# A change to a kernel

A Trainium2 kernel in raw Bass for eight cores. Each change is traced through the code before it is run; then its result is given, and at the end why.

## The inputs

From the reference program:

~~~python
D_MODEL = 1024
BATCH = 4
SEQ = 4096
DEPTH = 1
GRID_W = 64
NA_HEADS = 8
NA_HEAD_DIM = 64
NA_WIDTH = NA_HEADS * NA_HEAD_DIM
NA_WIN_ROWS = 8
NA_WIN_COLS = 16
F_GROUPS = 4
F_GROUP_DIM = 128
F_WIDTH = F_GROUPS * F_GROUP_DIM
MEM_TOKENS = 256
MEM_HEADS = 4
MEM_HEAD_DIM = 128
MEM_WIDTH = MEM_HEADS * MEM_HEAD_DIM
N_BRANCHES = 3
D_FF = 4 * D_MODEL
IN_WIDTH = 3 * NA_WIDTH + F_WIDTH + MEM_WIDTH + N_BRANCHES * D_MODEL
EPS = 1e-6
NEG_INF = -1e30
def setup_inputs(seed: int = 0) -> dict:
    key = jax.random.key(seed)
    ks = jax.random.split(key, 20)
    f32 = jnp.float32
    def w(k, shape, fan_in):
        return jax.random.normal(k, shape, f32) * (fan_in ** -0.5)
    def gain(k, n):
        return 1.0 + 0.02 * jax.random.normal(k, (n,), f32)
    return {
        "x": jax.random.normal(ks[0], (BATCH, SEQ, D_MODEL), f32),
        "mem": jax.random.normal(ks[1], (BATCH, MEM_TOKENS, D_MODEL), f32),
        "norm1_g": gain(ks[2], D_MODEL),
        "w_in": w(ks[3], (D_MODEL, IN_WIDTH), D_MODEL),
        "b_gate": 0.01 * jax.random.normal(ks[4], (N_BRANCHES * D_MODEL,), f32),
        "na_q_g": gain(ks[5], NA_HEAD_DIM),
        "na_k_g": gain(ks[6], NA_HEAD_DIM),
        "na_rpb": 0.1 * jax.random.normal(ks[7], (NA_HEADS, 2 * NA_WIN_ROWS - 1, 2 * NA_WIN_COLS - 1), f32),
        "w_na_o": w(ks[8], (NA_WIDTH, D_MODEL), NA_WIDTH),
        "w_f": w(ks[9], (F_WIDTH, D_MODEL), F_WIDTH),
        "mem_norm_g": gain(ks[10], D_MODEL),
        "w_mem_kv": w(ks[11], (D_MODEL, 2 * MEM_WIDTH), D_MODEL),
        "mem_q_g": gain(ks[12], MEM_HEAD_DIM),
        "mem_k_g": gain(ks[13], MEM_HEAD_DIM),
        "w_mem_o": w(ks[14], (MEM_WIDTH, D_MODEL), MEM_WIDTH),
        "w_out": w(ks[15], (D_MODEL, D_MODEL), D_MODEL),
        "norm2_g": gain(ks[16], D_MODEL),
        "w_ff1": w(ks[17], (D_MODEL, D_FF), D_MODEL),
        "w_ff2": w(ks[18], (D_FF, D_MODEL), D_FF),
    }
~~~

## The kernel

This version passes the check below. Parts that the changes do not touch are left out, as marked.

~~~python
from contextlib import ExitStack
import numpy as np
import ml_dtypes
import concourse.bass as bass
import concourse.mybir as mybir
from concourse.bass_utils import run_bass_kernel_spmd
F32 = mybir.dt.float32
BF16 = mybir.dt.bfloat16
AF = mybir.ActivationFunctionType
ALU = mybir.AluOpType
EPS = 1e-6
NEG = -1e30
D = 1024
SEQ = 4096
NOWN = 2048
NFR = 18
NA_NCH = 13
def na_band(tl):
    if tl < 2:
        return 0, 4, 4 * tl
    return tl - 2, 5, 8
V_G1, V_G2, V_GM, V_BG, V_QG, V_KG, V_MQG, V_MKG = 0, 8, 16, 24, 48, 49, 50, 51
NVEC = 64
NBLK = 17
MEM_BLK = 5
def _mixed(*lists):
    return [it for its in zip(*lists) for it in its]
def _tb(kind, tb):
    return [(kind, tb, hp) for hp in range(4)]
def _vt(t0, n=4):
    return [("v", t, 0) for t in range(t0, t0 + n)]
ITEMS = (_vt(0) + _tb("k", 0) + _tb("q", 0) + _mixed(_vt(4), _tb("k", 1), _tb("q", 1))
         + [("mk", 0, 0), ("mv", 0, 0), ("mk", 0, 2), ("mv", 1, 0)] + _mixed(_vt(8), _tb("k", 2), _tb("q", 2))
         + _mixed(_tb("q", 3)[:3], _tb("k", 3)[:3], _vt(12, 3)) + [("q", 3, 3), ("k", 3, 3), ("k", 4, 0), ("v", 15, 0), ("k", 4, 2)]
         + _vt(16, 2))
NORMED = [i for i, it in enumerate(ITEMS) if it[0] in ("k", "q", "mk")]
UNIT = {i: u for u, i in enumerate(NORMED)}
NU1 = len(NORMED)
LAST_MEM = ITEMS.index(("mv", 1, 0))
LAST_Q = ITEMS.index(("q", 3, 3))
SLOTS = [("f", i) for i in range(30)] + [("q", 0), ("f", 30), ("q", 1), ("f", 31)]
SUMS_AFTER = {0: 1, 5: 2, 9: 3, 13: 4, 17: 5, 21: 6, 24: 7, 26: 8, 28: 9, 31: 10, 34: 11, 37: 12, 40: 13, 43: 14, 46: 15, 49: 16}
SQ_AFTER = {3: 2, 7: 3, 10: 4, **{i: n + 1 for i, n in SUMS_AFTER.items() if 4 <= n < NBLK - 1}}
CAST_AFTER = {1: 1, 6: 2}
WU_AFTER, QZ_AFTER = (34, 41), 53
def h_block(n):
    return n if n < MEM_BLK else n - 1
def is_pair(it):
    return it[0] == "mk" or (it[0] == "k" and it[1] == 4)
BIAS_AT = len(ITEMS) - 4
def blocks_needed(it):
    kind, a, b = it
    if kind in ("mk", "mv"):
        return MEM_BLK + 1
    last = a // 2 if kind == "v" else min(2 * a + 1, 8)
    return (last if last < MEM_BLK else last + 1) + 1
SB = [0]
for _n in range(64):
    SB.append(SB[-1] + (na_band(_n % 16)[1] + 1) // 2)
SCORE_BANKS, OUT_BANKS = (0, 1, 2, 7), (3, 4)
H0, H1 = slice(0, 64), slice(64, 128)
HT_OFF = 0
R1_OFF = 32768
KT_OFF, VA_OFF, QT_OFF = R1_OFF, R1_OFF + 9216, R1_OFF + 18576
KM_OFF, VM_OFF = R1_OFF + 26768, R1_OFF + 27792
W0 = R1_OFF + 28816
ARENA = W0 + 43008
def build():
    nc = bass.Bass("TRN2", target_bir_lowering=False)
    def dram(n, s, d, kind="ExternalInput"):
        return nc.dram_tensor(n, s, d, kind=kind).ap()
# ... lines 72 to 82 left out
    vecs_d = dram("vecs", [128, NVEC], F32)
    nab_d = dram("nabias", [4, 128, 2 * NA_NCH, 128], F32)
    tab_d = dram("ftab", [128, 32, 128], BF16)
    cst_d = dram("consts", [128, 4, 128], BF16)
# ... lines 87 to 89 left out
    def wview(w):
        return w.rearrange("(k p) c -> p k c", p=128)
    st = ExitStack()
    with st:
        def sb(n, s, d):
            return st.enter_context(nc.sbuf_tensor(n, s, d))
        def sem(n):
            return st.enter_context(nc.semaphore(n))
        ar = sb("arena", [128, ARENA], BF16)
        def reg(off, n):
            return ar[:, off:off + n]
        def regf(off, n):
            return ar[:, off:off + 2 * n].bitcast(F32)
        cst = sb("cst", [128, 4, 128], BF16)
# ... lines 104 to 107 left out
        ps = [st.enter_context(nc.psum_tensor("ps%d" % i, [128, 512], F32)) for i in range(8)]
        psb = [p[:].bitcast(BF16) for p in ps]
        ident, blk64, ones, row_dft = cst[:, 0, :], cst[:, 1, :], cst[:, 2, :], cst[:, 3, :]
        HT = reg(HT_OFF, 32768).rearrange("p (k t) -> p k t", k=8)
        KT = reg(KT_OFF, 9216).rearrange("p (h t) -> p h t", h=4)
        Va = reg(VA_OFF, NFR * 520).rearrange("p (f h e) -> p f h e", f=NFR, h=8)
        QT = reg(QT_OFF, 8192).rearrange("p (h t) -> p h t", h=4)
        kmT = reg(KM_OFF, 1024).rearrange("p (h t) -> p h t", h=4)
        vm = reg(VM_OFF, 1024).rearrange("p (c d) -> p c d", c=2)
        xb = [regf(W0 + 4096 * i, 2048) for i in range(3)]
        sq = [reg(W0 + 12288 + 2048 * i, 2048) for i in range(2)]
        hm = reg(W0 + 16384, 2048).rearrange("p (k t) -> p k t", k=8)
        rs = [regf(W0 + 18432 + 512 * i, 256) for i in range(2)]
        hsq = [reg(W0 + 19456 + 512 * i, 512) for i in range(2)]
        tf = [regf(W0 + 20480 + 1024 * i, 512) for i in range(2)]
        wkv = reg(W0 + 22528, 8192).rearrange("p (k c) -> p k c", k=8)
        wqkv = [reg(W0 + 30720 + 4096 * i, 4096).rearrange("p (k c) -> p k c", k=8) for i in range(3)]
        oT = reg(W0, 8192).rearrange("p (k t) -> p k t", k=4)
        PTr = [reg(W0 + 8192 + 1280 * i, 1280) for i in range(2)]
        PTm = [reg(W0 + 10752 + 1280 * i, 1280) for i in range(3)]
        Ur = [reg(W0 + 14592 + 512 * i, 512) for i in range(2)]
        Xr = [reg(W0 + 20480 + 512 * i, 512) for i in range(4)]
        wu = reg(W0 + 22528, 4096).rearrange("p (k c) -> p k c", k=8)
        wuf = regf(W0 + 26624, 2048).rearrange("p (k c) -> p k c", k=4)
        nab = [reg(o, 3328).rearrange("p (c q) -> p c q", c=26) for o in (W0 + 26624, W0 + 15616)]
        qzf = [reg(W0 + 30720 + 4096 * i, 4096) for i in range(2)]
        qzz = [q.rearrange("p (t h q) -> p t h q", t=16, h=2) for q in qzf]
        upper = HT[:, :, 2048:4096]
        XT = upper.rearrange("p k (j e) -> p k j e", j=4)
        ftab = reg(W0 + 38912, 4096).rearrange("p (j n) -> p j n", j=32)
        wmq = reg(QT_OFF, 4096).rearrange("p (k c) -> p k c", k=8)
        mtq = [regf(QT_OFF + 4096 + 1024 * i, 512) for i in range(3)]
        omT = reg(W0 + 8192, 8192).rearrange("p (k t) -> p k t", k=4)
        mqb = [reg(W0 + 18944 + 512 * i, 512) for i in range(2)]
        pt = [reg(W0 + 25600 + 512 * i, 512) for i in range(4)]
        msq = [reg(W0 + 27648 + 512 * i, 512) for i in range(2)]
        mtf = [regf(W0 + 28672 + 1024 * i, 512) for i in range(4)]
        Z = reg(W0 + 16384, 8192).rearrange("p (m t) -> p m t", m=4)
        wg = [reg(R1_OFF + 4096 * i, 4096) for i in range(2)]
        gws = [b[:, 0:3072].rearrange("p (b k c) -> p b k c", b=3, k=8) for b in wg]
        wos = [b[:, 3072:4096].rearrange("p (b k c) -> p b k c", b=2, k=4) for b in wg]
        Wf2 = reg(R1_OFF + 8192, 4096).rearrange("p (m c) -> p m c", m=4)
        wf = reg(R1_OFF + 12288, 4096).rearrange("p (g c) -> p g c", g=4)
        cwf = reg(R1_OFF + 16384, 11 * 128).rearrange("p (n c) -> p n c", n=11)
        wout = reg(R1_OFF + 12288, 8192).rearrange("p (k c) -> p k c", k=8)
        tmpf = [regf(R1_OFF + 20480 + 1024 * i, 512) for i in range(6)]
        mT = upper
        x1 = [regf(W0 + 8192 * ((tb + 3) % 4), 4096).rearrange("p (k t) -> p k t", k=8) for tb in range(4)]
        nsq = [reg(R1_OFF + 8192 + 512 * i, 512) for i in range(4)]
        nrs = [regf(R1_OFF + 10240 + 1024 * i, 512) for i in range(2)]
        h2T = HT[:, :, 0:2048]
        ffw = [W0 + 32768, R1_OFF]
        w1s = [reg(o, 4096).rearrange("p (k c) -> p k c", k=8) for o in ffw]
        w2s = [reg(o + 4096, 4096).rearrange("p (k c) -> p k c", k=4) for o in ffw]
        aTs = [upper[:, 4 * i:4 * i + 4, :] for i in range(2)]
        WORDER = ((2, 0), (1, 1), (0, 0))
        wst = [regf(o, 4096).rearrange("p (k c) -> p k c", k=8) for o in (W0 + 22528, QT_OFF)]
        def h_rows(k, r0, n):
            return HT[:, k, r0 * 64:(r0 + n) * 64]
        d_cst = sem("d_cst")
        d_x = [sem("d_x%d" % i) for i in range(3)]
        d_xa = sem("d_xa")
        d_wa, d_wb = [sem("d_wa%d" % i) for i in range(3)], [sem("d_wb%d" % i) for i in range(3)]
        v_cw, a_cw = sem("v_cw"), sem("a_cw")
        d_wkv, d_wu = sem("d_wkv"), sem("d_wu")
        a_warm = sem("a_warm")
        v_vec2, v_one = sem("v_vec2"), sem("v_one")
        a_sq, p_ss, a_ln, a_rs, v_h = sem("a_sq"), sem("p_ss"), sem("a_ln"), sem("a_rs"), sem("v_h")
        p_it, v_it = sem("p_it"), sem("v_it")
        f_sq, f_s, f_ln, f_ex = sem("f_sq"), sem("f_s"), sem("f_ln"), sem("f_ex")
        v_wu, g_qz, v_qz = sem("v_wu"), sem("g_qz"), sem("v_qz")
        d_nab, a_nab = [sem("d_nab%d" % i) for i in range(2)], sem("a_nab")
        p_s, a_e, v_pm, p_o = sem("p_s"), sem("a_e"), sem("v_pm"), sem("p_o")
        v_r, v_on, p_ot, a_ot = sem("v_r"), sem("v_on"), sem("p_ot"), sem("a_ot")
        p_u, v_u, p_x, a_x = sem("p_u"), sem("v_u"), sem("p_x"), sem("a_x")
        d_xo = [sem("d_xo%d" % i) for i in range(4)]
        d_xt, d_tab, p_z, az, vz = sem("d_xt"), sem("d_tab"), sem("p_z"), sem("a_z"), sem("v_z")
        d_wmq, p_mq, v_mq = sem("d_wmq"), sem("p_mq"), sem("v_mq")
        m_cp, m_sq, m_s, m_ln, m_ex = sem("m_cp"), sem("m_sq"), sem("m_s"), sem("m_ln"), sem("m_ex")
        p_ms, a_me, p_mo, p_md = sem("p_ms"), sem("a_me"), sem("p_mo"), sem("p_md")
        a_ml, a_mx, v_mo = sem("a_ml"), sem("a_mx"), sem("v_mo")
        d_wf, d_cwf, p_wf, v_wf = sem("d_wf"), sem("d_cwf"), sem("p_wf"), sem("v_wf")
        d_wg, d_wout = [sem("d_wg%d" % i) for i in range(2)], sem("d_wout")
# ... lines 191 to 196 left out
        FOLD = {0: [(0, 0), (1, 1)], 1: [(2, 2), (3, 3)], 2: [(0, 4), (1, 5), (2, 6), (3, 7)], 3: [(1, 8), (2, 9), (3, 10)]}
        FOLD_FIRST, FOLD_AT = {16: (1,), 18: (5,), 19: (7,)}, {15: (0,), 16: (2,), 17: (3, 4), 18: (6,)}
        FOLD_BANK = (5, 5, 5, 6, 5, 6, 5, 6)
        ZUSE = [(0, 0, "a"), (1, 0, "v"), (2, 64, "v"), (2, 0, "v"), (3, 64, "a")]
        RING = (0, 1, 5, 6, 2, 3, 7, 4)
        def z_bank(q):
            return ps[RING[q % 8]]
        def query_bank(i):
            return ps[i - 2 if i in (2, 3) else 5]
        def score_bank(m, c):
            return ps[(2, 7)[c] if m == 0 else c]
        BR = (0, 2, 1)
        def gate_banks(idx):
            return ps[RING[(2 * idx + 4) % 8]], ps[RING[(2 * idx + 5) % 8]]
        def z_taken(e, q):
            b, i = q // 5, q % 5
            if ZUSE[i][2] == "a":
                e.wait_ge(az, 2 * b + (1 if i == 0 else 2))
            else:
                e.wait_ge(vz, 3 * b + i)
        def sync_prog(e):
            def load_wa(n):
                wi, stage = WORDER[n]
                e.dma_start(out=wst[stage][:, 0:4, :], in_=wqkv_d[wi][:, 0:4, :]).then_inc(d_wa[wi], 16)
            def load_wb(n):
                wi, stage = WORDER[n]
                e.dma_start(out=wst[stage][:, 4:8, :], in_=wqkv_d[wi][:, 4:8, :]).then_inc(d_wb[wi], 16)
            def load_block(n):
                src = memt_d if n == MEM_BLK else xt_d[h_block(n)]
                e.dma_start(out=xb[n % 3], in_=src).then_inc(d_x[n % 3], 16)
# ... lines 227 to 248 left out
            for n in range(3, NBLK):
                e.wait_ge(v_h, 8 * (n - 2))
                load_block(n)
            e.wait_ge(p_it, len(ITEMS))
            e.dma_start(out=ftab, in_=tab_d).then_inc(d_tab, 16)
            for i in range(32):
# ... lines 255 to 264 left out
            def load_x(tb):
                for h in range(2):
                    e.dma_start(out=x1[tb][:, :, h * 256:(h + 1) * 256], in_=xt_d[2 * tb + h].rearrange("p (k t) -> p k t", k=8)).then_inc(d_xr[tb], 16)
# ... lines 268 to 272 left out
            for i in range(32):
                tb, d = i // 8, i % 8
                if d % 2 == 1 and i < 30:
                    e.wait_ge(v_f2, 7 * 32 + i + 1)
                    e.dma_start(out=y[tb, :, d - 1:d + 1, :], in_=x1[tb][:, d - 1:d + 1, :]).then_inc(d_y, 16)
                elif i >= 30:
                    e.wait_ge(v_f2, 7 * 32 + i + 1)
                    e.dma_start(out=y[tb, :, d, :], in_=x1[tb][:, d, :]).then_inc(d_y, 16)
            e.wait_ge(d_y, 17 * 16)
        def gpsimd_prog(e):
            def square(i):
                if i == 0:
                    e.wait_ge(v_pm, 48)
                e.wait_ge(m_cp, i + 1)
                if i >= 2:
                    e.wait_ge(m_s, i - 1)
                e.tensor_tensor(out=msq[i % 2], in0=mtq[i % 3], in1=mtq[i % 3], op=ALU.mult).then_inc(m_sq, 1)
            e.wait_ge(v_cw, 3)
            e.wait_ge(a_cw, 3)
            e.dma_start(out=wkv, in_=wview(w_mem_kv)).then_inc(d_wkv, 16)
            e.wait_ge(p_it, LAST_MEM + 1)
            e.dma_start(out=wuf, in_=wu_d[:, 0:4, :]).then_inc(d_wu, 16)
            e.wait_ge(v_wu, 4)
            e.dma_start(out=wuf, in_=wu_d[:, 4:8, :]).then_inc(d_wu, 16)
            e.wait_ge(v_wu, 8)
            e.dma_start(out=nab[0], in_=nab_d[0]).then_inc(d_nab[0], 16)
            e.wait_ge(p_it, LAST_Q + 1)
            e.memset(qzf[0].bitcast(F32), 0.0).then_inc(g_qz, 1)
            e.wait_ge(p_it, len(ITEMS))
            e.memset(qzf[1].bitcast(F32), 0.0).then_inc(g_qz, 1)
            for hp in range(1, 4):
                if hp == 1:
                    e.wait_ge(v_it, len(ITEMS))
                    e.wait_ge(v_h, 8 * NBLK)
                else:
                    e.wait_ge(v_pm, 16 * (hp - 1))
                e.dma_start(out=nab[hp % 2], in_=nab_d[hp]).then_inc(d_nab[hp % 2], 16)
            e.wait_ge(v_qz, 8)
            e.dma_start(out=wmq, in_=wmq_d).then_inc(d_wmq, 16)
            for i in range(3):
                square(i)
            e.wait_ge(p_o, 64)
            e.dma_start(out=wf, in_=w_f.rearrange("(g p) c -> p g c", p=128)).then_inc(d_wf, 16)
            for dc in range(2):
                e.dma_start(out=wg[dc], in_=wg_d[dc]).then_inc(d_wg[dc], 16)
            for i in range(3, 16):
                square(i)
            e.wait_ge(p_z, 20)
            e.dma_start(out=w1s[0], in_=w1_d[0]).then_inc(d_w1[0], 16)
            e.dma_start(out=w2s[0], in_=w2_d[0]).then_inc(d_w2[0], 16)
# ... lines 323 to 336 left out
        def wait_bank_read(e, g):
            grp, i = g // 48, g % 48
            if i < 16:
                e.wait_ge(a_rl, 16 * grp + i + 1)
            else:
                e.wait_ge(v_f2, 32 * grp + i - 16 + 1)
        def ff_bank(g):
            return ps[RING[(g + 6) % 8]]
        def out_bank(w):
            return ps[RING[(4 + w % 6) % 8]]
        def sums_bank(tb):
            return ps[RING[2 + tb % 2]]
        def merged_mul(idx):
            return (idx // 3) * 5 + (1, 2, 4)[idx % 3]
        def tensor_prog(e):
            def token_sums(n):
# ... lines 353 to 359 left out
                for k in range(8):
                    if n == 0 and k == 4:
                        e.wait_ge(a_sq, 2)
                    ins = e.matmul(out, lhsT=ones, rhs=sq[n % 2][:, k * 256:(k + 1) * 256], start=(k == 0), stop=(k == 7))
                ins.then_inc(p_ss, 1)
            def head_sums(i):
                u = UNIT[i]
                if u >= 2:
                    e.wait_ge(f_ln, u - 1)
                e.wait_ge(f_sq, u + 1)
                mat = ones if ITEMS[i][0] == "mk" else blk64
                e.matmul(ps[5 + u % 2][:], lhsT=mat, rhs=hsq[u % 2], start=True, stop=True).then_inc(f_s, 1)
            def project(i):
                kind, a, b = it = ITEMS[i]
                out = ps[i % 5][:]
                if i >= 5:
                    e.wait_ge(v_it, i - 4)
                if i > 0:
                    e.wait_ge(v_h, 8 * blocks_needed(it))
# ... lines 379 to 385 left out
                if is_pair(it):
                    for n in (b, b + 1):
                        half = out[:, (n - b) * 256:(n - b) * 256 + 256]
                        for k in range(8):
                            if kind == "mk":
                                ins = e.matmul(half, lhsT=wkv[:, k, n * 128:(n + 1) * 128], rhs=hm[:, k, :], start=(k == 0), stop=(k == 7))
                            else:
                                ins = e.matmul(half, lhsT=wqkv[1][:, k, n * 128:(n + 1) * 128], rhs=h_rows(k, 32, 4), start=(k == 0), stop=(k == 7))
                    ins.then_inc(p_it, 1)
                    return
                for k in range(8):
# ... lines 397 to 400 left out
                    if kind == "v":
                        ins = e.matmul(out, lhsT=h_rows(k, 2 * a, 2), rhs=wqkv[2][:, k, :], start=(k == 0), stop=(k == 7))
                    elif kind == "mv":
                        ins = e.matmul(out, lhsT=hm[:, k, a * 128:(a + 1) * 128], rhs=wkv[:, k, 512:1024], start=(k == 0), stop=(k == 7))
                    else:
                        w = wqkv["qkv".index(kind)][:, k, b * 128:(b + 1) * 128]
                        ins = e.matmul(out, lhsT=w, rhs=h_rows(k, 8 * a, 8), start=(k == 0), stop=(k == 7))
                ins.then_inc(p_it, 1)
            e.wait_ge(d_cst, 32)
            token_sums(0)
            for i in range(len(ITEMS)):
                project(i)
                if i - 1 in UNIT:
# ... lines 414 to 416 left out
            def slot_in(t, half):
                kind, i = SLOTS[t]
                out = ps[5 + t % 2][:]
                if half == 0 and t >= 2:
                    was, n = SLOTS[t - 2]
                    if was == "f":
                        e.wait_ge(a_x, n + 1)
                    else:
                        e.wait_ge(m_ln, n + 1)
                if kind == "q" and half == 0:
                    e.wait_ge(d_wmq, 16)
                for k in range(4 * half, 4 * half + 4):
# ... lines 429 to 434 left out
            def slot_out(t):
                kind, i = SLOTS[t]
                out = ps[5 + t % 2][:]
                if kind == "f":
                    e.wait_ge(v_u, i + 1)
                    e.matmul(out, lhsT=row_dft, rhs=Ur[i % 2], start=True, stop=True).then_inc(p_x, 1)
                else:
                    e.wait_ge(m_sq, i + 1)
                    e.matmul(out, lhsT=ones, rhs=msq[i % 2], start=True, stop=True).then_inc(m_s, 1)
            def scores(n):
                hp, tl = n // 16, n % 16
                b0, nb, voff = na_band(tl)
                if tl == 0:
                    e.wait_ge(v_qz, 2 * hp + 2)
                for j in range(nb):
                    use = SB[n] + j // 2
                    if j % 2 == 0 and use >= 4:
                        e.wait_ge(a_e, use - 3)
                    f = b0 + j
                    ins = e.matmul(ps[SCORE_BANKS[use % 4]][:, (j % 2) * 256:(j % 2) * 256 + 256], lhsT=KT[:, hp, f * 128:(f + 1) * 128],
                                   rhs=qzz[hp % 2][:, tl].rearrange("p h q -> p (h q)"), start=True, stop=True)
                    if j % 2 == 1 or j == nb - 1:
                        ins.then_inc(p_s, 1)
            def outputs(n):
                hp, tl, par = n // 16, n % 16, n % 2
                b0, nb, voff = na_band(tl)
                e.wait_ge(v_pm, n + 1)
                if n >= 2:
                    e.wait_ge(a_ot, n - 1)
                for hh in range(2):
                    for j in range(nb):
                        ins = e.matmul(ps[OUT_BANKS[par]][:, hh * 65:(hh + 1) * 65], lhsT=PTm[n % 3][:, j * 256 + hh * 128:j * 256 + (hh + 1) * 128],
                                       rhs=Va[:, b0 + j, 2 * hp + hh, :], start=(j == 0), stop=(j == nb - 1))
                ins.then_inc(p_o, 1)
            def turn_outputs(n):
                par = n % 2
                e.wait_ge(v_on, n + 1)
                e.transpose(out=psb[OUT_BANKS[par]][:, 512:640], in_=onb[par][:], identity=ident).then_inc(p_ot, 1)
            def query_projection(i):
                h, tb = i // 4, i % 4
                if i in (2, 3):
                    e.wait_ge(a_e, 179 + i)
                elif i == 4:
                    e.wait_ge(m_ln, 2)
                else:
                    e.wait_ge(m_cp, i)
                for k in range(8):
                    ins = e.matmul(query_bank(i)[:], lhsT=wmq[:, k, h * 128:(h + 1) * 128], rhs=h_rows(k, 8 * tb, 8), start=(k == 0), stop=(k == 7))
                ins.then_inc(p_mq, 1)
            def fold_wf(q):
# ... lines 485 to 488 left out
                if q == 0:
                    e.wait_ge(m_cp, 16)
                elif q == 3:
                    e.wait_ge(m_ln, 16)
                else:
                    e.wait_ge(v_wf, q if q < 3 else q - 1)
                for n, (g, i) in enumerate(FOLD[m]):
                    ins = e.matmul(ps[FOLD_BANK[q]][:], lhsT=cwf[:, i, :], rhs=wf[:, g, half * 512:(half + 1) * 512], start=(n == 0), stop=(n == len(FOLD[m]) - 1))
                ins.then_inc(p_wf, 1)
            e.wait_ge(f_ln, NU1)
            e.wait_ge(v_h, 8 * NBLK)
            e.wait_ge(v_wu, 8)
            slot_in(0, 0)
            slot_in(0, 1)
            e.wait_ge(v_it, len(ITEMS))
            e.wait_ge(a_ln, NBLK)
            for s in range(68):
# ... lines 506 to 511 left out
                if s in (64, 65):
                    query_projection(s - 62)
                if s % 2 == 0 and s // 2 < 34 and SLOTS[s // 2][0] == "f":
                    slot_out(s // 2)
                if 3 <= s < 67:
# ... lines 517 to 519 left out
            def column_dft(q):
# ... lines 521 to 542 left out
                ins.then_inc(p_z, 1)
            e.wait_ge(a_e, SB[64])
            for i in range(2, 20):
                if 3 <= i < 15:
# ... lines 547 to 549 left out
                if 3 <= i < 17:
# ... lines 551 to 555 left out
                    e.wait_ge(m_sq, u + 1)
                    e.matmul(ps[6][:], lhsT=ones, rhs=msq[u % 2], start=True, stop=True).then_inc(m_s, 1)
                if i == 19:
                    column_dft(0)
# ... lines 560 to 574 left out
                if 2 <= i < 18:
# ... lines 576 to 581 left out
                    for c in range(2):
                        e.matmul(score_bank(m, c)[:], lhsT=kmT[:, h, c * 128:(c + 1) * 128], rhs=mqb[m % 2], start=True, stop=True).then_inc(p_ms, 1)
                for q in FOLD_AT.get(i, ()):
                    fold_wf(q)
# ... lines 586 to 616 left out
            def norm_sums(w):
                tb, d = w // 8, w % 8
                if d == 0 and tb >= 2:
                    e.wait_ge(n_ln, tb - 1)
                elif w == 0:
                    e.wait_ge(a_g, 96)
                elif w == 8:
                    e.wait_ge(v_m, 160)
                e.wait_ge(n_sq, w + 1)
                e.matmul(sums_bank(tb)[:], lhsT=ones, rhs=nsq[w % 4], start=(d == 0), stop=(d == 7)).then_inc(n_s, 1)
# ... lines 627 to 673 left out
        def scalar_prog(e):
            def token_squares(n):
                if n == 0:
                    e.wait_ge(d_xa, 16)
                    e.activation(out=sq[0][:, 0:1024], in_=xb[0][:, 0:1024], func=AF.Square).then_inc(a_sq, 1)
                    e.wait_ge(d_x[0], 16)
                    e.activation(out=sq[0][:, 1024:2048], in_=xb[0][:, 1024:2048], func=AF.Square).then_inc(a_sq, 1)
                    return
                e.wait_ge(d_x[n % 3], 16 * (n // 3 + 1))
                if n >= 2:
                    e.wait_ge(p_ss, n - 1)
                e.activation(out=sq[n % 2], in_=xb[n % 3], func=AF.Square).then_inc(a_sq, 1)
            def token_rstd(n):
                e.wait_ge(p_ss, n + 1)
                if n >= 2:
                    e.wait_ge(v_h, 8 * (n - 1))
                r = rs[n % 2]
                e.activation(out=r, in_=ps[7][:, (n % 2) * 256:(n % 2) * 256 + 256], func=AF.Ln, scale=1.0 / D, bias=EPS).then_inc(a_ln, 1)
                e.wait_ge(a_ln, n + 1)
                e.activation(out=r, in_=r, func=AF.Exp, scale=-0.5).then_inc(a_rs, 1)
            def head_squares(i):
                u = UNIT[i]
                e.wait_ge(p_it, i + 1)
                if u >= 2:
                    e.wait_ge(f_s, u - 1)
                e.activation(out=hsq[u % 2], in_=ps[i % 5][:], func=AF.Square).then_inc(f_sq, 1)
            def head_rstd(i):
                u, t = UNIT[i], tf[UNIT[i] % 2]
                inv = 1.0 / 128 if ITEMS[i][0] == "mk" else 1.0 / 64
                e.wait_ge(f_s, u + 1)
                if u >= 2:
                    e.wait_ge(v_it, NORMED[u - 2] + 1)
                e.activation(out=t, in_=ps[5 + u % 2][:], func=AF.Ln, scale=inv, bias=EPS).then_inc(f_ln, 1)
                e.wait_ge(f_ln, u + 1)
                e.activation(out=t, in_=t, func=AF.Exp, scale=-0.5).then_inc(f_ex, 1)
            def cast_w(n):
                wi, stage = WORDER[n]
                e.wait_ge(d_wb[wi], 16)
                e.activation(out=wqkv[wi][:, 4:8, :], in_=wst[stage][:, 4:8, :], func=AF.Copy).then_inc(a_cw, 1)
            def bias_exp(hp, piece):
                if piece == 0:
                    e.wait_ge(d_nab[hp % 2], 16 * (hp // 2 + 1))
                c = slice(*((0, 7), (7, 14), (14, 20), (20, 26))[piece])
                e.activation(out=nab[hp % 2][:, c, :], in_=nab[hp % 2][:, c, :], func=AF.Exp).then_inc(a_nab, 1)
            e.dma_start(out=cst[:], in_=cst_d).then_inc(d_cst, 16)
            e.dma_start(out=vec[:], in_=vecs_d).then_inc(d_cst, 16)
# ... lines 720 to 738 left out
            def query_ln(u):
                t1 = mtf[u % 2]
                if u >= 2:
                    e.wait_ge(v_mq, u - 1)
                e.wait_ge(m_s, u + 1)
                e.activation(out=t1, in_=ps[5 if u < 2 else 6][:], func=AF.Ln, scale=1.0 / 128, bias=EPS).then_inc(m_ln, 1)
            def query_rstd(u):
                t1 = mtf[u % 2]
                e.wait_ge(m_ln, u + 1)
                e.activation(out=t1, in_=t1, func=AF.Exp, scale=-0.5).then_inc(m_ex, 1)
            for s in range(68):
                if s == 62:
                    query_ln(0)
                if s >= 4:
                    n = s - 4
                    hp, tl, par = n // 16, n % 16, n % 2
                    e.wait_ge(p_ot, n + 1)
                    e.activation(out=oT[:, hp, tl * 128:(tl + 1) * 128], in_=psb[OUT_BANKS[par]][:, 512:640], func=AF.Copy).then_inc(a_ot, 1)
                if s < 64:
                    n, tl, par = s, s % 16, s % 2
# ... lines 759 to 761 left out
                    for bi in range((nb + 1) // 2):
                        use = SB[n] + bi
                        ncol = min(512, (nb - 2 * bi) * 256)
                        e.wait_ge(p_s, use + 1)
                        e.activation(out=PTr[par][:, bi * 512:bi * 512 + ncol], in_=ps[SCORE_BANKS[use % 4]][:, 0:ncol], func=AF.Exp).then_inc(a_e, 1)
                if s == 62:
                    query_rstd(0)
# ... lines 769 to 809 left out
            for idx in range(96):
# ... lines 811 to 815 left out
                e.wait_ge(p_g, idx + 1)
                e.activation(out=tmpf[3 * (setn % 2) + pos], in_=gate_banks(idx)[0][:], func=AF.Sigmoid, bias=vec[:, bcol:bcol + 1]).then_inc(a_g, 1)
            def norm_rstd(tb):
                r = nrs[tb % 2]
                if tb >= 2:
                    e.wait_ge(v_ht, 8 * (tb - 1))
                e.wait_ge(n_s, 8 * tb + 8)
                e.activation(out=r, in_=sums_bank(tb)[:], func=AF.Ln, scale=1.0 / D, bias=EPS).then_inc(n_ln, 1)
                e.wait_ge(n_ln, tb + 1)
                e.activation(out=r, in_=r, func=AF.Exp, scale=-0.5).then_inc(n_rs, 1)
# ... lines 826 to 861 left out
        def vector_prog(e):
            def token_scale(n):
                e.wait_ge(a_rs, n + 1)
                gcol = V_GM if n == MEM_BLK else V_G1
                b = h_block(n)
                for k in range(8):
                    dst = hm[:, k, :] if n == MEM_BLK else HT[:, k, 256 * b:256 * b + 256]
                    e.scalar_tensor_tensor(out=dst, in0=xb[n % 3][:, k * 256:(k + 1) * 256], scalar=vec[:, gcol + k:gcol + k + 1],
                                           in1=rs[n % 2], op0=ALU.mult, op1=ALU.mult).then_inc(v_h, 1)
            def take(i):
                kind, a, b = it = ITEMS[i]
                src = ps[i % 5][:]
                if kind == "v":
                    e.wait_ge(p_it, i + 1)
                    e.tensor_copy(out=Va[:, a, :, 0:64], in_=src.rearrange("p (h d) -> p h d", h=8)).then_inc(v_it, 1)
                    return
                if kind == "mv":
                    e.wait_ge(p_it, i + 1)
                    e.tensor_copy(out=vm[:, a, :], in_=src).then_inc(v_it, 1)
                    return
                u = UNIT[i]
                e.wait_ge(f_ex, u + 1)
                t = tf[u % 2]
                if kind == "mk":
                    dst, gain = kmT[:, b:b + 2, :], vec[:, V_MKG:V_MKG + 1]
                elif is_pair(it):
                    dst, gain = KT[:, b:b + 2, 2048:2304], vec[:, V_KG:V_KG + 1]
                elif kind == "k":
                    dst, gain = KT[:, b, a * 512:a * 512 + 512], vec[:, V_KG:V_KG + 1]
                else:
                    dst, gain = QT[:, b, a * 512:a * 512 + 512], vec2[:, 0:1]
                if is_pair(it):
                    src, t = src.rearrange("p (b t) -> p b t", b=2), t.rearrange("p (b t) -> p b t", b=2)
                if it == ("q", 0, 0):
                    e.wait_ge(v_cw, 2)
                    e.wait_ge(a_cw, 2)
                e.scalar_tensor_tensor(out=dst, in0=src, scalar=gain, in1=t, op0=ALU.mult, op1=ALU.mult).then_inc(v_it, 1)
            e.memset(vec2[:, 2:3], 1.0).then_inc(v_one, 1)
            e.memset(Va[:, :, :, 64:65], 1.0).then_inc(v_one, 1)
# ... lines 901 to 903 left out
            e.wait_ge(v_vec2, 2)
            e.wait_ge(v_one, 2)
            def fold_wu(half):
                e.wait_ge(d_wu, 16 * (half + 1))
                w = wu[:, 4 * half:4 * half + 4, :]
                A, B = wuf[:, :, 0:256], wuf[:, :, 256:512]
                A4, B4 = A.rearrange("p k (g i) -> p k g i", g=4), B.rearrange("p k (g i) -> p k g i", g=4)
                e.tensor_tensor(out=w[:, :, 0:256], in0=A, in1=B, op=ALU.add).then_inc(v_wu, 1)
                e.tensor_tensor(out=w[:, :, 260:512].rearrange("p k (g i) -> p k g i", g=4), in0=A4[:, :, :, 1:64], in1=B4[:, :, :, 1:64], op=ALU.subtract).then_inc(v_wu, 1)
                e.wait_ge(v_wu, 4 * half + 1)
                e.tensor_copy(out=w[:, :, 0:256:64], in_=A[:, :, 0:256:64]).then_inc(v_wu, 1)
                e.tensor_copy(out=w[:, :, 256:260], in_=B[:, :, 0:256:64]).then_inc(v_wu, 1)
            def copy_queries(hp):
                for hh, pr in enumerate((H0, H1)):
                    e.tensor_copy(out=qzz[hp % 2][pr, :, hh, :], in_=QT[pr, hp, :].rearrange("p (t q) -> p t q", t=16)).then_inc(v_qz, 1)
            def cast_w(n):
                wi, stage = WORDER[n]
                e.wait_ge(d_wa[wi], 16)
                e.tensor_copy(out=wqkv[wi][:, 0:4, :], in_=wst[stage][:, 0:4, :]).then_inc(v_cw, 1)
            cast_w(0)
            token_scale(0)
            for i in range(len(ITEMS)):
                if i - 1 in UNIT:
                    take(i - 1)
                if i not in UNIT:
                    take(i)
                if i in SUMS_AFTER:
                    token_scale(SUMS_AFTER[i])
                if i in CAST_AFTER:
                    cast_w(CAST_AFTER[i])
                if i in WU_AFTER:
                    fold_wu(WU_AFTER.index(i))
                if i == QZ_AFTER:
                    e.wait_ge(g_qz, 1)
                    e.wait_ge(v_it, LAST_Q + 1)
                    copy_queries(0)
            def copy_mem_queries(i, bank):
                e.wait_ge(p_mq, i + 1)
                if i >= 3:
                    e.wait_ge(m_sq, i - 2)
                    e.wait_ge(v_mq, i - 2)
                e.tensor_copy(out=mtq[i % 3], in_=bank[:]).then_inc(m_cp, 1)
            def scale_mem_queries(u):
                e.wait_ge(m_ex, u + 1)
                if u >= 2:
                    e.wait_ge(p_ms, 2 * (u - 1))
                e.wait_ge(m_cp, u + 1)
                e.scalar_tensor_tensor(out=mqb[u % 2], in0=mtq[u % 3], scalar=vec2[:, 1:2], in1=mtf[u % 2], op0=ALU.mult, op1=ALU.mult).then_inc(v_mq, 1)
            for s in range(67):
                if s % 2 == 0 and SLOTS[s // 2][0] == "q":
                    copy_mem_queries(SLOTS[s // 2][1], ps[5 + s // 2 % 2])
                elif s % 2 == 0:
                    i = SLOTS[s // 2][1]
                    e.wait_ge(p_u, i + 1)
# ... lines 958 to 960 left out
                if s >= 3:
                    n = s - 3
                    par = n % 2
                    pov = ps[OUT_BANKS[par]][:, 0:130].rearrange("p (h e) -> p h e", h=2)
                    e.wait_ge(p_o, n + 1)
                    e.reciprocal(out=rc[:, 2 * par:2 * par + 2], in_=pov[:, :, 64]).then_inc(v_r, 1)
                    if n >= 2:
                        e.wait_ge(p_ot, n - 1)
                    e.wait_ge(v_r, n + 1)
                    e.tensor_tensor(out=onb[par][:].rearrange("p (h d) -> p h d", h=2), in0=pov[:, :, 0:64],
                                    in1=rc[:, 2 * par:2 * par + 2].unsqueeze(2).to_broadcast([128, 2, 64]), op=ALU.mult).then_inc(v_on, 1)
                if s < 64:
                    n, hp, tl, par = s, s // 16, s % 16, s % 2
                    b0, nb, voff = na_band(tl)
                    if tl == 0:
                        e.wait_ge(a_nab, 4 * hp + 4)
                    e.wait_ge(a_e, SB[n + 1])
                    if n >= 3:
                        e.wait_ge(p_o, n - 2)
                    e.tensor_tensor(out=PTm[n % 3][:, 0:nb * 256], in0=PTr[par][:, 0:nb * 256],
                                    in1=nab[hp % 2][:, 2 * voff:2 * (voff + nb), :].rearrange("p c q -> p (c q)"), op=ALU.mult).then_inc(v_pm, 1)
                    if tl == 4 and hp < 3:
                        if hp == 0:
                            e.wait_ge(g_qz, 2)
                        else:
                            e.wait_ge(p_s, SB[16 * hp])
                        copy_queries(hp + 1)
                if s == 64:
                    scale_mem_queries(0)
                if s in (65, 66):
                    copy_mem_queries(s - 63, query_bank(s - 63))
            scale_mem_queries(1)
            def store_wf(q):
                m, half = q // 2, q % 2
                e.wait_ge(p_wf, q + 1)
                e.tensor_copy(out=Wf2[:, m, half * 512:(half + 1) * 512], in_=ps[FOLD_BANK[q]][:]).then_inc(v_wf, 1)
            for i in range(3, 21):
                for q in FOLD_FIRST.get(i, ()) if i < 19 else ():
                    store_wf(q)
# ... lines 1000 to 1022 left out
            for idx in range(96):
                setn, pos = idx // 3, idx % 3
                dc, tb = setn // 4, setn % 4
                acc, sg = tmpf[3 * (setn % 2)], tmpf[3 * (setn % 2) + pos]
                e.wait_ge(a_g, idx + 1)
                e.wait_ge(p_y, idx + 1)
                e.tensor_tensor(out=sg, in0=sg, in1=gate_banks(idx)[1][:], op=ALU.mult).then_inc(v_m, 1)
                done += 1
                if pos == 0:
                    continue
                e.wait_ge(v_m, done)
                dst = acc if pos == 1 else mT[:, dc, tb * 512:(tb + 1) * 512]
                e.tensor_tensor(out=dst, in0=acc, in1=sg, op=ALU.add).then_inc(v_m, 1)
                done += 1
            def normed(tb, d):
                e.wait_ge(n_rs, tb + 1)
                e.scalar_tensor_tensor(out=h2T[:, d, tb * 512:(tb + 1) * 512], in0=x1[tb][:, d, :], scalar=vec[:, V_G2 + d:V_G2 + d + 1],
                                       in1=nrs[tb % 2], op0=ALU.mult, op1=ALU.mult).then_inc(v_ht, 1)
            for w in range(32):
# ... lines 1042 to 1044 left out
                e.wait_ge(p_x1, w + 1)
                e.tensor_tensor(out=x1[tb][:, d, :], in0=out_bank(w)[:], in1=x1[tb][:, d, :], op=ALU.add).then_inc(v_x1, 1)
                if tb >= 1 and d >= 4:
                    normed(tb - 1, 2 * d - 8)
# ... lines 1049 to 1051 left out
            for grp in range(8):
                for i in range(32):
# ... lines 1054 to 1056 left out
                    if grp >= 1:
                        e.wait_ge(v_f2, 32 * (grp - 1) + i + 1)
                    e.tensor_tensor(out=x1[tb][:, d, :], in0=ff_bank(g)[:], in1=x1[tb][:, d, :], op=ALU.add).then_inc(v_f2, 1)
        with nc.Block() as block:
            @block.tensor
            def _(e):
                tensor_prog(e)
            @block.scalar
            def _(e):
                scalar_prog(e)
            @block.vector
            def _(e):
                vector_prog(e)
            @block.gpsimd
            def _(e):
                gpsimd_prog(e)
            @block.sync
            def _(e):
                sync_prog(e)
    return nc
def _grid_rows(hf):
    r = np.arange(64)
    return r if hf == 0 else 63 - r
def _na_table(rpb, hf):
    rpb = np.asarray(rpb, np.float32)
    row = _grid_rows(hf)
    tab = np.full((8, NA_NCH, 128, 128), NEG, np.float32)
    loc, col = np.arange(128) // 64, np.arange(128) % 64
    cs = np.clip(col - 8, 0, 48)
    for tl in (0, 1, 5):
        b0, nb, voff = na_band(tl)
        qrow = row[2 * tl + loc]
        rs = np.clip(qrow - 4, 0, 56)
        for j in range(nb):
            krow = row[2 * (b0 + j) + loc]
            dr = krow[:, None] - qrow[None, :]
            rowok = (krow[:, None] >= rs[None, :]) & (krow[:, None] < rs[None, :] + 8)
            colok = (col[:, None] >= cs[None, :]) & (col[:, None] < cs[None, :] + 16)
            dri = np.clip(dr + 7, 0, 14)
            dci = np.clip(col[:, None] - col[None, :], -15, 15) + 15
            tab[:, voff + j] = np.where((rowok & colok)[None], rpb[:, dri, dci], NEG)
    tab = tab.reshape(4, 2, NA_NCH, 128, 128).transpose(0, 3, 2, 1, 4).reshape(4, 128, 2 * NA_NCH, 128)
    return np.ascontiguousarray(tab)
def _bf16(a):
    return np.ascontiguousarray(a.astype(np.float32)).astype(ml_dtypes.bfloat16)
def _row_dft(hf):
    out = np.zeros((64, 2, 2, 2, 32))
    r, j = _grid_rows(hf)[:, None], np.arange(32)[None, :]
    ang = 2.0 * np.pi * ((r * j) % 64) / 64.0
    im = -np.sin(ang)
    im[:, 0] = np.where(r[:, 0] % 2 == 0, 1.0, -1.0)
    for c in range(2):
        out[:, c, c, 0] = np.cos(ang)
        out[:, c, c, 1] = im
    return out.reshape(128, 128)
def _column_dft(hf):
    c = np.arange(64, dtype=np.int64)[:, None]
    k2 = _grid_rows(hf)[:32].astype(np.int64)[None, :]
    out = np.zeros((2, 64, 32, 2, 2, 32))
    for j in range(32):
        for h in range(2):
# ... lines 1118 to 1125 left out
            out[0, :, j, 1, h], out[1, :, j, 1, h] = -si, s * co
    return _bf16(out.reshape(128, 32, 128))
def _fold_tables():
    m = np.arange(128)
    nrm = 1.0 / np.sqrt(4096.0 * 128.0)
    full = np.zeros((4, 128, 512))
    for g in range(4):
        for i in range(64):
            full[g, :, g * 64 + i] = np.cos(2.0 * np.pi * ((m * i) % 128) / 128.0) * nrm
        full[g, :, 256 + g] = np.where(m % 2 == 0, 1.0, -1.0) * nrm
        for i in range(1, 64):
            full[g, :, 260 + g * 63 + i - 1] = np.sin(2.0 * np.pi * ((m * i) % 128) / 128.0) * nrm
    pick = [(0, 0), (1, 0), (2, 1), (3, 1), (0, 2), (1, 2), (2, 2), (3, 2), (1, 3), (2, 3), (3, 3)]
    return _bf16(np.stack([full[g][:, c * 128:(c + 1) * 128] for g, c in pick], axis=1))
def _consts(hf):
    c = np.zeros((128, 4, 128))
    c[:, 0] = np.eye(128)
    c[:64, 1, :64] = 1.0
    c[64:, 1, 64:] = 1.0
    c[:, 2] = 1.0
    c[:, 3] = _row_dft(hf)
    return _bf16(c)
def _vecs(norm1_g, norm2_g, mem_norm_g, b_gate, na_q_g, na_k_g, mem_q_g, mem_k_g):
    v = np.zeros((128, NVEC), np.float32)
    v[:, V_G1:V_G1 + 8] = np.asarray(norm1_g, np.float32).reshape(8, 128).T
    v[:, V_G2:V_G2 + 8] = np.asarray(norm2_g, np.float32).reshape(8, 128).T
    v[:, V_GM:V_GM + 8] = np.asarray(mem_norm_g, np.float32).reshape(8, 128).T
    v[:, V_BG:V_BG + 24] = np.asarray(b_gate, np.float32).reshape(24, 128).T
    v[:, V_QG] = np.tile(np.asarray(na_q_g, np.float32), 2)
    v[:, V_KG] = np.tile(np.asarray(na_k_g, np.float32), 2)
    v[:, V_MQG] = np.asarray(mem_q_g, np.float32)
    v[:, V_MKG] = np.asarray(mem_k_g, np.float32)
    return v
def _chunks(w):
    return np.ascontiguousarray(w.reshape(-1, 128, w.shape[1]).transpose(1, 0, 2))
# ... lines 1161 to 1193 left out
_NC_CACHE = {}
def kernel(**inputs):
    maps = make_in_maps(**inputs)
    if "nc" not in _NC_CACHE:
        _NC_CACHE["nc"] = build()
    nc = _NC_CACHE["nc"]
    res = run_bass_kernel_spmd(nc, maps, core_ids=list(range(8)))
    out = np.zeros((4, SEQ, D), np.float32)
    for c in range(8):
        b, hf = c // 2, c % 2
        own = np.asarray(res.results[c]["y"]).transpose(0, 3, 2, 1).reshape(32, 64, D)
        out[b].reshape(64, 64, D)[_grid_rows(hf)[:32]] = own
    return out
~~~

## The check

Each version is built for the chip and then run in the instruction-level simulator with its race detector on. The run must end, and the outputs must be finite and agree with the reference within bounds. A version can fail by a data race, a semaphore race, a deadlock, NaN or inf, wrong values, a read of memory that it has not written, or a refusal by the build. The simulator fills memory that was never written with NaN and refuses most reads of bytes that still belong to an earlier tile. The race detector takes semaphore waits and drains, with what follows from them, as order. Queue order serves between TensorE's matmuls and transposes, except in the row-tile case below; on another engine it does not order a compute instruction's write after an earlier compute instruction's read, whatever the distance. It also counts as data races, when nothing orders them, two engines on one PSUM bank and 32-partition quadrant, reads included; two matmuls from different row tiles of one tiling mode into one bank and quadrant; and two Pool instructions in which different Q7 cores both read or both write the same 16 partitions, the cores being counted from each operand's start partition. A wait on an engine's compute instruction covers its earlier compute instructions. Most reads of SBUF or PSUM bytes last written under another tensor's name are refused, padding included.

## Change 1, to the kernel above

~~~diff
--- before.py
+++ after.py
@@ -37,12 +37,11 @@
 UNIT = {i: u for u, i in enumerate(NORMED)}
 NU1 = len(NORMED)
 LAST_MEM = ITEMS.index(("mv", 1, 0))
-LAST_Q = ITEMS.index(("q", 3, 3))
 SLOTS = [("f", i) for i in range(30)] + [("q", 0), ("f", 30), ("q", 1), ("f", 31)]
 SUMS_AFTER = {0: 1, 5: 2, 9: 3, 13: 4, 17: 5, 21: 6, 24: 7, 26: 8, 28: 9, 31: 10, 34: 11, 37: 12, 40: 13, 43: 14, 46: 15, 49: 16}
 SQ_AFTER = {3: 2, 7: 3, 10: 4, **{i: n + 1 for i, n in SUMS_AFTER.items() if 4 <= n < NBLK - 1}}
 CAST_AFTER = {1: 1, 6: 2}
-WU_AFTER, QZ_AFTER = (34, 41), 53
+WU_AFTER = (34, 41)
 def h_block(n):
     return n if n < MEM_BLK else n - 1
 def is_pair(it):
@@ -54,6 +53,10 @@
         return MEM_BLK + 1
     last = a // 2 if kind == "v" else min(2 * a + 1, 8)
     return (last if last < MEM_BLK else last + 1) + 1
+def score_place(n, j, hh):
+    return (SB[n] + hh, 128 * j) if j < 4 else (SB[n] + 2, 128 * hh)
+def prob_place(j, hh):
+    return 512 * hh + 128 * j if j < 4 else 1024 + 128 * hh
 SB = [0]
 for _n in range(64):
     SB.append(SB[-1] + (na_band(_n % 16)[1] + 1) // 2)
@@ -130,13 +133,11 @@
         wu = reg(W0 + 22528, 4096).rearrange("p (k c) -> p k c", k=8)
         wuf = regf(W0 + 26624, 2048).rearrange("p (k c) -> p k c", k=4)
         nab = [reg(o, 3328).rearrange("p (c q) -> p c q", c=26) for o in (W0 + 26624, W0 + 15616)]
-        qzf = [reg(W0 + 30720 + 4096 * i, 4096) for i in range(2)]
-        qzz = [q.rearrange("p (t h q) -> p t h q", t=16, h=2) for q in qzf]
         upper = HT[:, :, 2048:4096]
         XT = upper.rearrange("p k (j e) -> p k j e", j=4)
         ftab = reg(W0 + 38912, 4096).rearrange("p (j n) -> p j n", j=32)
         wmq = reg(QT_OFF, 4096).rearrange("p (k c) -> p k c", k=8)
-        mtq = [regf(QT_OFF + 4096 + 1024 * i, 512) for i in range(3)]
+        mtq = [regf(W0 + 34816 + 1024 * i, 512) for i in range(3)]
         omT = reg(W0 + 8192, 8192).rearrange("p (k t) -> p k t", k=4)
         mqb = [reg(W0 + 18944 + 512 * i, 512) for i in range(2)]
         pt = [reg(W0 + 25600 + 512 * i, 512) for i in range(4)]
@@ -175,7 +176,7 @@
         a_sq, p_ss, a_ln, a_rs, v_h = sem("a_sq"), sem("p_ss"), sem("a_ln"), sem("a_rs"), sem("v_h")
         p_it, v_it = sem("p_it"), sem("v_it")
         f_sq, f_s, f_ln, f_ex = sem("f_sq"), sem("f_s"), sem("f_ln"), sem("f_ex")
-        v_wu, g_qz, v_qz = sem("v_wu"), sem("g_qz"), sem("v_qz")
+        v_wu = sem("v_wu")
         d_nab, a_nab = [sem("d_nab%d" % i) for i in range(2)], sem("a_nab")
         p_s, a_e, v_pm, p_o = sem("p_s"), sem("a_e"), sem("v_pm"), sem("p_o")
         v_r, v_on, p_ot, a_ot = sem("v_r"), sem("v_on"), sem("p_ot"), sem("a_ot")
@@ -296,10 +297,6 @@
             e.dma_start(out=wuf, in_=wu_d[:, 4:8, :]).then_inc(d_wu, 16)
             e.wait_ge(v_wu, 8)
             e.dma_start(out=nab[0], in_=nab_d[0]).then_inc(d_nab[0], 16)
-            e.wait_ge(p_it, LAST_Q + 1)
-            e.memset(qzf[0].bitcast(F32), 0.0).then_inc(g_qz, 1)
-            e.wait_ge(p_it, len(ITEMS))
-            e.memset(qzf[1].bitcast(F32), 0.0).then_inc(g_qz, 1)
             for hp in range(1, 4):
                 if hp == 1:
                     e.wait_ge(v_it, len(ITEMS))
@@ -307,7 +304,7 @@
                 else:
                     e.wait_ge(v_pm, 16 * (hp - 1))
                 e.dma_start(out=nab[hp % 2], in_=nab_d[hp]).then_inc(d_nab[hp % 2], 16)
-            e.wait_ge(v_qz, 8)
+            e.wait_ge(p_s, SB[32])
             e.dma_start(out=wmq, in_=wmq_d).then_inc(d_wmq, 16)
             for i in range(3):
                 square(i)
@@ -444,17 +441,16 @@
             def scores(n):
                 hp, tl = n // 16, n % 16
                 b0, nb, voff = na_band(tl)
-                if tl == 0:
-                    e.wait_ge(v_qz, 2 * hp + 2)
                 for j in range(nb):
-                    use = SB[n] + j // 2
-                    if j % 2 == 0 and use >= 4:
-                        e.wait_ge(a_e, use - 3)
                     f = b0 + j
-                    ins = e.matmul(ps[SCORE_BANKS[use % 4]][:, (j % 2) * 256:(j % 2) * 256 + 256], lhsT=KT[:, hp, f * 128:(f + 1) * 128],
-                                   rhs=qzz[hp % 2][:, tl].rearrange("p h q -> p (h q)"), start=True, stop=True)
-                    if j % 2 == 1 or j == nb - 1:
-                        ins.then_inc(p_s, 1)
+                    for hh, pr in enumerate((H0, H1)):
+                        use, pos = score_place(n, j, hh)
+                        if j in (0, 4) and pos in (0, hh * 128 if j == 4 else 0) and use >= 4:
+                            e.wait_ge(a_e, use - 3)
+                        ins = e.matmul(ps[SCORE_BANKS[use % 4]][:, pos:pos + 128], lhsT=KT[pr, hp, f * 128:(f + 1) * 128],
+                                       rhs=QT[pr, hp, tl * 128:(tl + 1) * 128], start=True, stop=True, tile_position=(hh * 64, 0))
+                        if j == 3 or (j == 4 and hh == 1):
+                            ins.then_inc(p_s, 1)
             def outputs(n):
                 hp, tl, par = n // 16, n % 16, n % 2
                 b0, nb, voff = na_band(tl)
@@ -463,7 +459,7 @@
                     e.wait_ge(a_ot, n - 1)
                 for hh in range(2):
                     for j in range(nb):
-                        ins = e.matmul(ps[OUT_BANKS[par]][:, hh * 65:(hh + 1) * 65], lhsT=PTm[n % 3][:, j * 256 + hh * 128:j * 256 + (hh + 1) * 128],
+                        ins = e.matmul(ps[OUT_BANKS[par]][:, hh * 65:(hh + 1) * 65], lhsT=PTm[n % 3][:, prob_place(j, hh):prob_place(j, hh) + 128],
                                        rhs=Va[:, b0 + j, 2 * hp + hh, :], start=(j == 0), stop=(j == nb - 1))
                 ins.then_inc(p_o, 1)
             def turn_outputs(n):
@@ -913,9 +909,6 @@
                 e.wait_ge(v_wu, 4 * half + 1)
                 e.tensor_copy(out=w[:, :, 0:256:64], in_=A[:, :, 0:256:64]).then_inc(v_wu, 1)
                 e.tensor_copy(out=w[:, :, 256:260], in_=B[:, :, 0:256:64]).then_inc(v_wu, 1)
-            def copy_queries(hp):
-                for hh, pr in enumerate((H0, H1)):
-                    e.tensor_copy(out=qzz[hp % 2][pr, :, hh, :], in_=QT[pr, hp, :].rearrange("p (t q) -> p t q", t=16)).then_inc(v_qz, 1)
             def cast_w(n):
                 wi, stage = WORDER[n]
                 e.wait_ge(d_wa[wi], 16)
@@ -933,10 +926,6 @@
                     cast_w(CAST_AFTER[i])
                 if i in WU_AFTER:
                     fold_wu(WU_AFTER.index(i))
-                if i == QZ_AFTER:
-                    e.wait_ge(g_qz, 1)
-                    e.wait_ge(v_it, LAST_Q + 1)
-                    copy_queries(0)
             def copy_mem_queries(i, bank):
                 e.wait_ge(p_mq, i + 1)
                 if i >= 3:
@@ -979,12 +968,6 @@
                         e.wait_ge(p_o, n - 2)
                     e.tensor_tensor(out=PTm[n % 3][:, 0:nb * 256], in0=PTr[par][:, 0:nb * 256],
                                     in1=nab[hp % 2][:, 2 * voff:2 * (voff + nb), :].rearrange("p c q -> p (c q)"), op=ALU.mult).then_inc(v_pm, 1)
-                    if tl == 4 and hp < 3:
-                        if hp == 0:
-                            e.wait_ge(g_qz, 2)
-                        else:
-                            e.wait_ge(p_s, SB[16 * hp])
-                        copy_queries(hp + 1)
                 if s == 64:
                     scale_mem_queries(0)
                 if s in (65, 66):
@@ -1095,8 +1078,14 @@
             dri = np.clip(dr + 7, 0, 14)
             dci = np.clip(col[:, None] - col[None, :], -15, 15) + 15
             tab[:, voff + j] = np.where((rowok & colok)[None], rpb[:, dri, dci], NEG)
-    tab = tab.reshape(4, 2, NA_NCH, 128, 128).transpose(0, 3, 2, 1, 4).reshape(4, 128, 2 * NA_NCH, 128)
-    return np.ascontiguousarray(tab)
+    tab = tab.reshape(4, 2, NA_NCH, 128, 128).transpose(0, 3, 2, 1, 4)
+    out = np.zeros((4, 128, 2 * NA_NCH, 128), np.float32)
+    for tl in (0, 1, 5):
+        _, nb, voff = na_band(tl)
+        for j in range(nb):
+            for hh in range(2):
+                out[:, :, 2 * voff + prob_place(j, hh) // 128] = tab[:, :, voff + j, hh]
+    return out
 def _bf16(a):
     return np.ascontiguousarray(a.astype(np.float32)).astype(ml_dtypes.bfloat16)
 def _row_dft(hf):
~~~

### Trace

1. The diff in its order.
 - `LAST_Q`, `QZ_AFTER` removed: item-loop constants.
 - `score_place`, `prob_place` added: score bank use and column, probability column.
 - `qzf`, `qzz` removed; `mtq` moves from `QT_OFF + 4096` to `W0 + 34816`.
 - Semaphores `g_qz`, `v_qz` removed.
 - Pool: two memsets and their `p_it` waits removed; the `wmq` load waits for `p_s >= SB[32]` instead of `v_qz >= 8`.
 - `scores`: one 128-row matmul per chunk becomes two 64-row matmuls with `tile_position=(hh * 64, 0)`, reading `QT` directly.
 - `outputs`: `PTm` columns through `prob_place`.
 - Vector: `copy_queries` and its three call sites removed, with the waits on `g_qz`, `v_it` and `p_s`.
 - Host: `_na_table` reorders its columns.

2. Constants. A search of the printed lines finds no remaining use of `LAST_Q`, `QZ_AFTER`, `qzz`, `g_qz` or `v_qz`. `score_place` names `SB`, which is defined below it, but runs only inside `build()`. This closes.

3. Layout agreement. For nb = 4, heads 0 and 1 fill banks SB[n] and SB[n]+1, columns 0:512 each. ACT copies bank use bi to `PTr[par][:, bi * 512:bi * 512 + ncol]`, so head 0 is at 0..511 and head 1 at 512..1023. `prob_place` gives `512 * hh + 128 * j`, the same. For nb = 5, chunk 4 goes to the third use at columns 0 and 128; ACT's third ncol is min(512, 256) = 256, landing at 1024..1279; `prob_place(4, hh)` is 1024 + 128·hh. The host index `2 * voff + prob_place(j, hh) // 128` spans 0..7 at voff 0, 8..15 at voff 4, 16..25 at voff 8: 26 columns, each written once. The multiply is elementwise over the same order, so the values agree.

4. Operands of the new matmul. K is 64, `KT[pr, ...]` and `QT[pr, ...]` both start at partition 0 or 64, and the row position is 0 or 64 likewise. The output starts at partition 0, matching column 0. The Trainium skill's tensor engine page requires the row position to follow the operands' start partition, which holds. Zero padding of the other head is no longer needed because the contraction covers only one head's 64 rows.

5. Who writes `QT` before the first read? `take` writes it and increments `v_it`; TensorE has `e.wait_ge(v_it, len(ITEMS))` before the slot loop `for s in range(68)`. `KT` is covered by the same wait. This closes.

6. `wmq` over `QT`. `wmq` is 4096 columns at `QT_OFF`, the pairs hp 0 and 1 of `QT` (2048 each). Their readers are now the score matmuls n = 0..31. `p_s` counts one per use, so `p_s >= SB[32]` covers all of them. Pairs 2 and 3 lie at `QT_OFF + 4096` on, where `mtq` formerly stood; `mtq` has left.

7. `mtq` at its new place takes W0+34816 to W0+37888. Before it: `wqkv[1]`, read by k projections ended before `p_it` 's last value and thus before `v_it`'s last. The first `mtq` write is at s = 60. After it: `w1s[0]` (W0+32768..36864) and `w2s[0]` (36864..40960), loaded after `p_z >= 20`. Vector's last read of `mtq` feeds `mqb`, which the memory score matmuls read, and the squares feed `m_s`; the column DFT matmuls come after these on TensorE. Part of that ordering sits in left-out lines of the query loop, so it is not fully printed. `ftab` begins at 38912, above `mtq`; `x1` ends at W0+32768, below.

8. Pool's removed waits. After `nab[0]` the next Pool work is `nab[1]`, at W0+15616..18944 over `sq`, `hm` and `rs`. It keeps `v_it >= len(ITEMS)` and `v_h >= 8 * NBLK`, which follow the readers of those buffers. No removed memset supplied data to anything else.

9. Score semaphore counts. n = 0 has uses 0 and 1: at j = 3 the matmul of head 0 increments `p_s` to 1 and head 1 to 2. n = 1 has uses 2, 3. n = 2 (nb 5) has uses 4, 5, 6; j = 3 increments twice, j = 4 with hh = 1 once. The total per tile is `SB[n+1] - SB[n]`, as ACT expects. ACT reads of uses 0 and 1 both follow their last writers, as matmuls complete in program order.

10. Can the earlier waits deadlock? For n = 2, j = 0: use 4 waits `a_e >= 1`, use 5 waits `a_e >= 2`; at j = 4, use 6 waits `a_e >= 3`, the read of use 2 from tile 1. All belong to tiles whose increments were already issued. For n = 63, use SB[63]+2 waits for a use four earlier, in tile 62. No cycle.

11. Bank sharing between row tiles, chunks 0 to 3. Do matmuls of row tile 0 and row tile 64 meet in one bank? `score_place(n, j, hh)` for j < 4 gives use SB[n] + hh, so n = 2 puts head 0 in bank 0 and head 1 in bank 1. Reuse of a bank by the other row tile, such as use 4 after use 0, passes ACT's read through `a_e`. This closes.

12. Bank sharing, chunk 4. `else (SB[n] + 2, 128 * hh)` gives the same use for both heads. At n = 2 that is use 6, `SCORE_BANKS[2]`, which is PSUM bank 2: head 0 writes columns 0:128 with `tile_position=(0, 0)`, head 1 writes columns 128:256 with `tile_position=(64, 0)`, both over all 128 partitions. The two are adjacent on the queue. Does anything order them? Head 1's `e.wait_ge(a_e, use - 3)` is `a_e >= 3`, the value head 0 already met, an ACT event of tile 1. Head 0's matmul has no increment: `if j == 3 or (j == 4 and hh == 1)`. So there is only queue order.

13. Does queue order suffice? The check excepts row tiles, and the Trainium skill's PSUM page states that two TensorE writes from different row tiles of one tiling mode into one bank and quadrant collide, with nothing in hardware to serialize them. The columns differ but the bank and all four quadrants are shared. This holds for every tile with nb = 5, that is tl = 2..15 in each of four pairs, on every schedule.

14. Weighing. Layout, table, counts, `QT` lifetime and the `mtq` move hold in the printed lines; values would likely be right apart from the collision. The unordered pair of chunk-4 score matmuls in PSUM bank 2 at n = 2 is certain and comes before any output. The forecast is a data race reported as a PSUM bank conflict between row tiles.

Verdict before the run: it fails with a data race (chance of passing: 4 in 100).

### Result

The version failed with a data race.

~~~text
PsumBankConflict: PSUM bank conflict (core 0): PE WRITE(ps2) and the earlier PE WRITE(ps2) both use PSUM bank 2, partitions 0-31, and nothing orders them: the earlier instruction is PE instruction #694 and engine PE is only synchronized with PE instructions through #680. PSUM collision: two Tensor Engine matmuls from different row tiles (stationary operands at SBUF partitions 0 and 64, tiling mode 64x128) write the same PSUM bank quadrant (partitions 0-127 and 0-127) without ordering. The PE array runs different row tiles of one tiling mode concurrently; on trn2 this is NRT error 1004 (PSUM_COLLISION) at 4 or more fp32 columns per matmul and silently wrong sums at 1-2 columns.
Prior Instruction I-1075 :  PE Matmult out=[dt.float32@ps2_set:[[512, 128], [1, 128]]] in=[dt.bfloat16@arena_set+51600:[[104592, 64], [1, 128]], dt.bfloat16@arena_set+33280:[[104592, 64], [1, 128]]] start_tensor_calc=True stop_tensor_calc=True tile_size=(64, 128) tile_position=(0, 0) 
Current Instruction I-1077 :  PE Matmult out=[dt.float32@ps2_set+128:[[512, 128], [1, 128]]] in=[dt.bfloat16@arena_set+6745488:[[104592, 64], [1, 128]], dt.bfloat16@arena_set+6727168:[[104592, 64], [1, 128]]] start_tensor_calc=True stop_tensor_calc=True tile_size=(64, 128) tile_position=(64, 0)  update:S[p_s]++1
~~~

## Trying a fix

Steps 12 and 13 found this. I-1075 is head 0's chunk 4 at column 0, tile (0, 0), I-1077 is head 1's at ps2 column 128, tile (64, 0); #694 is beyond the synchronized #680. A completion wait between the pair can supply the order.

~~~diff
--- before.py
+++ after.py
@@ -177,5 +177,5 @@
         p_it, v_it = sem("p_it"), sem("v_it")
         f_sq, f_s, f_ln, f_ex = sem("f_sq"), sem("f_s"), sem("f_ln"), sem("f_ex")
-        v_wu = sem("v_wu")
+        v_wu, p_sc = sem("v_wu"), sem("p_sc")
         d_nab, a_nab = [sem("d_nab%d" % i) for i in range(2)], sem("a_nab")
         p_s, a_e, v_pm, p_o = sem("p_s"), sem("a_e"), sem("v_pm"), sem("p_o")
@@ -452,4 +452,7 @@
                         if j == 3 or (j == 4 and hh == 1):
                             ins.then_inc(p_s, 1)
+                        elif j == 4:
+                            ins.then_inc(p_sc, 1)
+                            e.wait_ge(p_sc, 14 * hp + tl - 1)
             def outputs(n):
                 hp, tl, par = n // 16, n % 16, n % 2
~~~

Head 0's chunk 4 now counts on its own semaphore and TensorE waits for it before head 1's. Each pair has 14 such tiles, starting at tl = 2, so the target is 14 * hp + tl - 1. The producer is already issued, so no deadlock arises, and `p_s` keeps its counts. Chunks 0 to 3 use separate banks. The moved `mtq`, whose ordering rests partly on left-out lines, is the remaining risk, and a small one. Chance of passing: 88 in 100.

The patched version passed the check.

The run confirms that ordering the two chunk-4 matmuls clears the conflict and that no second fault was hidden; the patched version was not run on a chip. `e.wait_ge(p_sc, 14 * hp + tl - 1)` is a real completion wait, so it cures the fault. It gives up the overlap of those two matmuls in 56 tiles and keeps the rest of the change. The `mtq` move was not tested alone.

## Why change 1 failed

The deciding rule is in the Trainium skill's PSUM page and in the message: different row tiles may not access one bank and quadrant together, and software must order them. Before the change, one 128-row matmul against zero-padded `qzz` wrote both heads, so there were no row tiles to collide. A chip would be harmed: by the same sources, matmuls 128 fp32 columns wide give error 1004 (not run here).

The trace in hindsight. Steps 12 and 13 decided it, with the right bank, tile and rule. Step 11 has one false example: "Reuse of a bank by the other row tile, such as use 4 after use 0". Use 0 (n = 0) and use 4 (n = 2) are both head 0. A true case is use 7 (n = 3, head 0) after use 3 (n = 1, head 1), both in bank 7, ordered by `a_e` >= 4, so the finding stands. Step 1 miscounts: the diff removes two call sites of `copy_queries`, `copy_queries(0)` and `copy_queries(hp + 1)`, not three; nothing later rests on it. Step 7 rested partly on left-out lines of the query loop. The patched version keeps the `mtq` move and the new `wmq` wait and passes, which settles that doubt for the simulator.

To carry over. When one full-height matmul is split into two at different `tile_position` rows, check every two matmuls from different row tiles of one tiling mode that write one PSUM bank and quadrant, the odd last chunk included, for a completion wait or an explicit drain that orders them, the wait either directly or through another engine's wait and read, as `a_e` does here; disjoint columns and queue order do not serve between row tiles of one tiling mode.
